# A change to a kernel

A Trainium2 kernel in raw Bass. Each change is traced through the code before it is run; then its result is given, and at the end why.

## The inputs

From the reference program:

~~~python
D_MODEL = 1024
BATCH = 1
SEQ = 1024
DEPTH = 2
N_A = max(1, DEPTH // 2)
N_B = DEPTH - N_A
D_RNN = 1280
RNN_BLOCKS = 10
RNN_BW = D_RNN // RNN_BLOCKS
CONV_WIDTH = 4
LRU_C = 8.0
N_HEADS = 8
QK_NOPE = 128
QK_ROPE = 64
V_DIM = 128
KV_RANK = 256
Q_RANK = 384
ROPE_THETA = 10000.0
Q_BLOCK = 128
ATTN_SCALE = (QK_NOPE + QK_ROPE) ** -0.5
EPS = 1e-6
DA_HEADS = 8
DA_HEAD_DIM = 64
DA_WIDTH = DA_HEADS * 2 * DA_HEAD_DIM
SSD_WIDTH = D_MODEL
SSD_HEAD_DIM = 64
SSD_HEADS = SSD_WIDTH // SSD_HEAD_DIM
SSD_GROUPS = 2
SSD_STATE = 128
SSD_CONV = 4
SSD_CHUNK = 128
SSD_CONV_DIM = SSD_WIDTH + 2 * SSD_GROUPS * SSD_STATE
SW_HEADS = 16
SW_KV_HEADS = 2
SW_GQ = SW_HEADS // SW_KV_HEADS
SW_HEAD_DIM = 64
SW_WIDTH = SW_HEADS * SW_HEAD_DIM
SW_KV_WIDTH = SW_KV_HEADS * SW_HEAD_DIM
WINDOW = 128
EPS_2 = 1e-5
N_EVEN = (DEPTH + 1) // 2
N_ODD = DEPTH // 2
EVEN_IN = 4 * DA_WIDTH + SSD_WIDTH + SSD_CONV_DIM + SSD_HEADS
ODD_IN = 2 * SW_WIDTH + 2 * SW_KV_WIDTH
def setup_inputs(seed=0):
    out = dict(first_inputs(seed))
    for name, value in second_inputs(seed + 1).items():
        if name != "x":
            out[name + "_2"] = value
    return out
def setup_inputs(seed=0):
    import zlib
    import numpy as np
    out = dict(_drawn_inputs(seed))
    spreads = {}
    factors = {'norm_a': 4.263,
     'b_rg': 8.0,
     'b_ig': 8.0,
     'norm_kv': 8.0,
     'kv_norm': 8.0,
     'norm_b': 8.0,
     'q_norm': 8.0,
     'norm_a_2': 2.871,
     'conv_b_a_2': 3.682,
     'ssd_norm_a_2': 4.879,
     'lambda_q1_a_2': 4.699,
     'lambda_k1_a_2': 8.0,
     'subln_a_2': 8.0,
     'norm_c_2': 8.0,
     'b_in_c_2': 5.678,
     'final_norm_2': 22.661,
     'd_skip_a_2': 7.371,
     'sinks_c_2': 36.39}
    for name, (base, spread) in spreads.items():
        noise = np.random.default_rng([zlib.crc32(name.encode()), seed]).standard_normal(out[name].shape)
        drawn = base * np.exp(spread * noise) if base else spread * noise
        out[name] = __import__('jax').numpy.asarray(drawn.astype(out[name].dtype))
    for name, factor in factors.items():
        out[name] = (out[name] * factor).astype(out[name].dtype)
    return out
~~~

## The kernel

This version passes the check below. Parts that the changes do not touch are left out, as marked.

~~~python
from contextlib import ExitStack
import numpy as np
import concourse.bass as bass
from concourse import mybir
from concourse.alu_op_type import AluOpType as ALU
F32 = mybir.dt.float32
F32R = mybir.dt.float32r
ACT = mybir.ActivationFunctionType
AX = mybir.AxisListType
P = 128
S = 1024
HALF = 512
D = 1024
DT = D // P
QT = S // P
QG = 2 * P
# ... lines 17 to 20 left out
DA_SCALE = 64.0 ** -0.5
LAMBDA_INIT = 0.2
SSD_HEADS, HD = 16, 64
CONV_TILES, Z_TILES = 12, 8
SW_PAIRS = 8
EPS1, EPS2 = 1e-6, 1e-5
# ... lines 27 to 34 left out
VEC, _at = {}, 0
for _n, _w in VEC_LAYOUT:
    VEC[_n] = _at
    _at += _w
VECS = _at
ROW_LAYOUT = [("a_log", 16), ("d_skip", 16), ("sinks", 16), ("lq1", 64), ("lk1", 64), ("lq2", 64),
              ("lk2", 64), ("slopes8", 16)]
ROW, _at = {}, 0
for _n, _w in ROW_LAYOUT:
    ROW[_n] = _at
    _at += _w
ROWS = _at
class Core:
# ... lines 48 to 51 left out
    def sem(self, name):
        return self.ctx.enter_context(self.nc.semaphore(name))
    def sems(self, prefix, names):
        s = {n: self.nc.alloc_semaphore(name=f"{prefix}_{n}") for n in names.split()}
        self.stage_sems += s.values()
        return s
# ... lines 58 to 62 left out
    def __init__(self, eng, sem, per=0, b=0):
        self.eng, self.sem, self.base, self.n = eng, sem, per * b, 0
# ... lines 65 to 68 left out
def bank(ap, n):
    return ap[:, n * HALF:(n + 1) * HALF]
def as_f32(ap):
    return ap.bitcast(F32)
# ... lines 73 to 75 left out
        self.before = (j0 + h) // 2 + (per // 2) * i
# ... lines 77 to 93 left out
def three_passes(pe, out, w_hi, w_lo, x_hi, x_lo, first, last):
    pe.matmul(out, w_hi, x_hi, start=first, stop=False)
    pe.matmul(out, w_hi, x_lo, start=False, stop=False)
    return pe.matmul(out, w_lo, x_hi, start=False, stop=last)
# ... lines 98 to 104 left out
        mm = three_passes(pe, bank(acc, n), k.w_hi_sb[:, t.slot, w], k.w_lo_sb[:, t.slot, w],
                          bank(k.xh[:, x0 + kt, :], n), bank(k.xl[:, x0 + kt, :], n), kt == 0, kt == kts - 1)
# ... lines 107 to 111 left out
        mm = multiply_part(pe, k, t, acc, kt, kts, wk0, x0)
    return mm
STATS = "ss v sd chain diag rb"
def stats_pe_sum(pe, k, s, b, ss, inv, squares_sum=None):
    sq = k.stat_sq if squares_sum is None else squares_sum
# ... lines 117 to 119 left out
        mm = pe.matmul(ss[:, t:t + 1], sq[:, t * P:(t + 1) * P], k.inv_col[:, inv:inv + 1],
                       start=True, stop=True)
# ... lines 122 to 125 left out
        mm = pe.matmul(bank(rb, n), k.ones[:, :], bank(k.stat_diag, n), start=True, stop=True)
# ... lines 127 to 130 left out
def stats_dve(dve, k, s, b, ss, eps):
    v, sd, r, u = (k.stat[:, n, :] for n in range(4))
    dve.wait_ge(s["ss"], b + 1)
    dve.tensor_scalar(v, ss[:, 0:QT], eps, None, ALU.add).then_inc(s["v"], 1)
    link = Link(dve, s["chain"], 5, b)
# ... lines 136 to 194 left out
def squares(k, prefix, src_tile, tiles):
    nc = k.nc
    s = k.sems(prefix, "one sum")
    with ExitStack() as c:
        sq = c.enter_context(nc.sbuf_tensor(prefix + "_sq", [P, 2, S], F32))
# ... lines 200 to 273 left out
def project_scratch(k, prefix, y0, kts, with_squares):
# ... lines 275 to 278 left out
    with ExitStack() as c:
        raw = c.enter_context(nc.sbuf_tensor(prefix + "_raw", [P, 4, S], F32))
        sq = c.enter_context(nc.sbuf_tensor(prefix + "_sq", [P, 2, S], F32))
# ... lines 282 to 340 left out
def project_long(k, prefix, y0, kts):
# ... lines 342 to 345 left out
    with ExitStack() as c:
        raw = c.enter_context(nc.sbuf_tensor(prefix + "_raw", [P, 4, S], F32))
        sq = c.enter_context(nc.sbuf_tensor(prefix + "_sq", [P, 2, S], F32))
# ... lines 349 to 367 left out
        def _(pe):
            def output(i, o, begun):
                one, two = tiles(i, o)
                acc = k.acc[:, o, :]
                pe.wait_ge(k.w_lo[one.slot], one.before + 1)
                if begun:
                    pe.wait_ge(k.acc_free[two.slot], two.before - 1)
                for kt in range(DT):
                    if not begun and o == 0:
                        pe.wait_ge(s["lo"], kt + 1)
                    mm = multiply_part(pe, k, one, acc, kt, kts)
                mm.then_inc(k.tile_done[one.slot], 1)
                pe.wait_ge(k.w_lo[two.slot], two.before + 1)
                if not begun and o == 0:
                    pe.wait_ge(s["lo"], kts)
                for d in range(extra):
                    w = slice(d * P, (d + 1) * P)
                    for n in range(2):
                        mm = three_passes(pe, bank(acc, n), k.w_hi_sb[:, two.slot, w], k.w_lo_sb[:, two.slot, w],
                                          bank(x2h[:, d, :], n), bank(x2l[:, d, :], n), False, d == extra - 1)
                mm.then_inc(k.tile_done[two.slot], 1)
# ... lines 389 to 439 left out
        link(dve.scalar_tensor_tensor(out=p, in0=p, scalar=c, in1=w, op0=ALU.add, op1=ALU.mult))
    link(dve.scalar_tensor_tensor(out=p, in0=p, scalar=1.0, in1=u, op0=ALU.add, op1=ALU.mult))
    link(dve.tensor_scalar(p, p, 2.0, None, ALU.mult))
    link(dve.scalar_tensor_tensor(out=out, in0=x, scalar=0.0, in1=p, op0=ALU.max, op1=ALU.add))
# ... lines 444 to 465 left out
def rglru(k):
# ... lines 467 to 471 left out
    with ExitStack() as c:
        def sb(name, cols=S, dt=F32):
            return c.enter_context(nc.sbuf_tensor("rnn_" + name, [P, cols], dt))
# ... lines 475 to 515 left out
        def _(act):
            with act.Fori(0, iters) as i:
                for q in range(2):
                    b = 2 * i + q
                    tx, tgate, tr, tnext = (Tile(j0, 3 * q + h, per, i) for h in range(4))
# ... lines 521 to 548 left out
        def _(dve):
            dve.memset(u[:, 0:3], 0.0).then_inc(s["edge"], 1)
            dve.wait_ge(s["edge"], 1)
            with dve.Fori(0, iters) as i:
                for q in range(2):
                    b = 2 * i + q
                    tx, tgate, tr, tnext = (Tile(j0, 3 * q + h, per, i) for h in range(4))
# ... lines 556 to 688 left out
def mla_gates(k, ckv, cq):
# ... lines 690 to 693 left out
    with ExitStack() as c:
        tg = c.enter_context(nc.sbuf_tensor("mlag_tg", [P, S], F32))
        g = c.enter_context(nc.sbuf_tensor("mlag_g", [P, 2, S], F32))
        sq = c.enter_context(nc.sbuf_tensor("mlag_sq", [P, 2, S], F32))
# ... lines 698 to 782 left out
def mla_heads(k, ka, kb, rope, t12):
# ... lines 784 to 788 left out
    with ExitStack() as c:
        def sb(name, shape, dt=F32):
            return c.enter_context(nc.sbuf_tensor("mlah_" + name, shape, dt))
# ... lines 792 to 801 left out
        turned, out_v = k.acc[:, 1, 0:HALF], k.acc[:, 1, HALF:HALF + QG]
# ... lines 803 to 805 left out
        def heads(eng, head):
            with eng.Fori(0, MLA_HEADS // 2 - 1) as i:
                for par in range(2):
                    head(i, par, False)
            for par in range(2):
                head(MLA_HEADS // 2 - 1, par, par == 1)
# ... lines 812 to 977 left out
        def dve_max(dve, b, t):
            N = QT * b + t
            st = k.att[:, :, t % 2, 0:1]
# ... lines 981 to 984 left out
        def dve_norm(dve, b, t):
            N = QT * b + t
            st = k.att[:, :, t % 2, 0:1]
# ... lines 988 to 1065 left out
def differential_attention(k, tables):
# ... lines 1067 to 1072 left out
    with ExitStack() as c:
        def sb(name, shape, dt=F32):
            return c.enter_context(nc.sbuf_tensor("da_" + name, shape, dt))
# ... lines 1076 to 1083 left out
        turned, out_v = k.acc[:, 1, 0:HALF], k.acc[:, 1, HALF:HALF + QG]
# ... lines 1085 to 1093 left out
        def heads(eng, head):
            with eng.Fori(0, DA_HEADS - 1) as b:
                head(b, False)
            head(DA_HEADS - 1, True)
# ... lines 1098 to 1247 left out
        def _(act):
# ... lines 1249 to 1257 left out
            def head(b, last):
                for t in range(QT):
                    for m in range(2):
                        act.wait_ge(s["shifted"], 2 * (QT * b + t) + m + 1)
                        act.wait_ge(s["p"], QT * b + t)
                        act.activation(probs[m][:, 0:att_keys(t)], k.aux[:, m, 0:att_keys(t)], ACT.Exp,
                                       scale=DA_SCALE, bias=k.att[:, 1, t % 2, m:m + 1],
                                       accum_out=k.att[:, 2, t % 2, m:m + 1]).then_inc(s["exp"], 1)
# ... lines 1266 to 1314 left out
        def dve_max(dve, b, t, m):
            st = k.att[:, :, t % 2, m:m + 1]
# ... lines 1317 to 1322 left out
        def _(dve):
# ... lines 1324 to 1339 left out
            def head(b, last):
                for t in range(QT):
                    nk = att_keys(t)
                    st = k.att[:, :, t % 2, :]
# ... lines 1344 to 1394 left out
def ssd(k):
    with ExitStack() as outer:
        tab = outer.enter_context(k.nc.sbuf_tensor("ssd_tab", [P, QT, 5, SSD_HEADS], F32))
# ... lines 1398 to 1400 left out
def conv_tiles(k):
# ... lines 1402 to 1405 left out
    with ExitStack() as c:
# ... lines 1407 to 1410 left out
        def _(sp):
            with sp.Fori(0, iters) as i:
                for h in range(2):
                    load_ahead(sp, k, j0, h, 2, i)
                    sp.wait_ge(s["y"], 2 * i + h + 1)
                    sp.dma_start(k.g_dram[bass.ds(2 * i + h, 1)].rearrange("a p c -> (a p) c"), y[:, :]
                                 ).then_inc(s["stored"], 16)
            sp.wait_ge(s["stored"], 16 * CONV_TILES)
# ... lines 1419 to 1426 left out
        def _(act):
            with act.Fori(0, iters) as i:
                for h in range(2):
# ... lines 1430 to 1434 left out
                    act.activation(xc[:, :], k.acc[:, t.slot, :], ACT.Identity,
                                   scale=k.vec[:, bass.ds(VEC["conv_w2"] + 36 + b, 1)],
                                   bias=k.vec[:, bass.ds(VEC["conv_b2"] + b, 1)]).then_inc(k.acc_free[t.slot], 1)
                    act.wait_ge(s["taps"], 3 * b + 3)
                    act.activation(tg[:, :], xc[:, :], ACT.Tanh).then_inc(s["tanh"], 1)
        @block.vector
        def _(dve):
            dve.memset(u[:, 0:3], 0.0).then_inc(s["edge"], 1)
            dve.wait_ge(s["edge"], 1)
            with dve.Fori(0, iters) as i:
                for h in range(2):
# ... lines 1446 to 1453 left out
                    dve.wait_ge(s["tanh"], b + 1)
                    dve.wait_ge(s["stored"], 16 * b)
                    dve.scalar_tensor_tensor(out=y[:, :], in0=tg[:, :], scalar=1.0, in1=xc[:, :],
                                             op0=ALU.add, op1=ALU.mult).then_inc(s["y"], 1)
def step_sizes_and_z(k, tab):
# ... lines 1459 to 1462 left out
    s = k.sems("dt", "zero turned link mag e ea neg da cs diff exps csc cst stored stored0 stored1")
    with ExitStack() as c:
# ... lines 1465 to 1471 left out
        def by_chunk(ap):
            return ap.rearrange("p (c h) -> p c h", h=SSD_HEADS)
        def z_tile(i, h):
            return Tile(j0, 1 + h, 2, i)
        def rounds(eng, tile, between):
# ... lines 1477 to 1480 left out
            with eng.Fori(peeled, iters) as i:
# ... lines 1482 to 1484 left out
        def _(sp):
            def tile(i, h):
# ... lines 1487 to 1489 left out
                sp.dma_start(k.z_dram[bass.ds(2 * i + h, 1)].rearrange("a p c -> (a p) c"), z[:, h, :]
                             ).then_inc(s[f"stored{h}"], 16)
            def store_cs():
                sp.wait_ge(s["cst"], 1)
                sp.dma_start(k.cs_dram.rearrange("c (h l) -> (c h) l", l=P), cst).then_inc(s["stored"], 16)
            load_ahead(sp, k, j0, 0, 2, 0)
            rounds(sp, tile, {3: store_cs})
            sp.wait_ge(s["stored"], 16)
            for h in range(2):
                sp.wait_ge(s[f"stored{h}"], 16 * iters)
        @block.tensor
        def _(pe):
# ... lines 1502 to 1505 left out
            def turn_steps():
                pe.wait_ge(k.acc_free[t_dt.slot], t_dt.before + 1)
                for q in range(QT):
                    mm = pe.transpose(k.aux[:, 0, q * P:(q + 1) * P], raw[:, q * P:(q + 1) * P], k.ident[:, :])
                mm.then_inc(s["turned"], 1)
            def sums():
                pe.wait_ge(s["da"], 1)
                pe.matmul(k.aux[:, 1, 0:w], k.triu[:, :], da, start=True, stop=True)
                pe.matmul(k.aux[:, 1, HALF:HALF + w], k.ones[:, :], da, start=True, stop=True).then_inc(s["cs"], 1)
            def turn_sums():
                pe.wait_ge(s["csc"], 1)
                pe.transpose(k.aux[:, 0, 0:w], cs, k.ident[:, :]).then_inc(s["turned"], 1)
# ... lines 1518 to 1521 left out
        def _(act):
            def tile(i, h):
# ... lines 1524 to 1526 left out
                act.wait_ge(s[f"stored{h}"], 16 * i)
                act.activation(z[:, h, :], k.acc[:, t.slot, :], ACT.Copy).then_inc(k.acc_free[t.slot], 1)
            def exp_steps():
                act.wait_ge(s["mag"], 1)
                act.activation(e, mag, ACT.Exp, scale=-1.0).then_inc(s["e"], 1)
            def exp_sums():
                act.wait_ge(s["diff"], 1)
                act.activation(tab[:, :, 2, :], tab[:, :, 1, :], ACT.Exp).then_inc(s["exps"], 1)
                act.activation(tab[:, :, 3:5, :], tab[:, :, 3:5, :], ACT.Exp).then_inc(s["exps"], 1)
            split_hi(act, k, z_tile(0, 0))
            act.activation(a, k.row[:, ROW["a_log"]:ROW["a_log"] + SSD_HEADS], ACT.Exp).then_inc(s["ea"], 1)
            rounds(act, tile, {0: exp_steps, 3: exp_sums})
        @block.vector
        def _(dve):
            def tile(i, h):
                split_lo(dve, k, Tile(j0, 2 + h, 2, i))
            def steps():
                dve.wait_ge(s["turned"], 1)
                link = Link(dve, s["link"])
                link(dve.tensor_copy(by_chunk(x), k.aux[:, 0, :].rearrange("p (c h) -> p c h", h=P)[:, :, 0:SSD_HEADS]))
                softplus_front(link, dve, x, neg, mag).then_inc(s["mag"], 1)
                dve.wait_ge(s["e"], 1)
                softplus_back(link, dve, x, e, u, v, p, neg)
                link(dve.tensor_copy(tab[:, :, 0, :], by_chunk(neg)))
                dve.wait_ge(s["ea"], 1)
                link(dve.tensor_scalar(a, a, -1.0, None, ALU.mult))
                dve.tensor_tensor(by_chunk(da), by_chunk(neg), a.unsqueeze(1).to_broadcast([P, QT, SSD_HEADS]),
                                  ALU.mult).then_inc(s["da"], 1)
            def sums():
                dve.wait_ge(s["cs"], 1)
                dve.tensor_copy(cs, k.aux[:, 1, 0:w]).then_inc(s["neg"], 1)
                dve.wait_ge(s["neg"], 1)
                dve.tensor_copy(tab[:, :, 1, :], by_chunk(cs)).then_inc(s["csc"], 1)
                dve.tensor_copy(tab[:, :, 4, :], by_chunk(k.aux[:, 1, HALF:HALF + w])).then_inc(s["neg"], 1)
                dve.wait_ge(s["neg"], 2)
                dve.wait_ge(s["csc"], 1)
                dve.tensor_tensor(tab[:, :, 3, :], tab[:, :, 4, :], tab[:, :, 1, :], ALU.subtract).then_inc(s["diff"], 1)
            def copy_sums():
                dve.wait_ge(s["turned"], 2)
                dve.tensor_copy(cst, k.aux[:, 0, 0:w]).then_inc(s["cst"], 1)
            dve.memset(raw[:, :], 0.0).then_inc(s["zero"], 1)
            split_lo(dve, k, z_tile(0, 0))
            dve.wait_ge(k.tile_done[t_dt.slot], t_dt.before + 1)
            dve.wait_ge(s["zero"], 1)
            dve.tensor_scalar(raw[0:SSD_HEADS, :], k.acc[0:SSD_HEADS, t_dt.slot, :],
                              k.vec[0:SSD_HEADS, VEC["dt_bias"]:VEC["dt_bias"] + 1], None,
                              ALU.add).then_inc(k.acc_free[t_dt.slot], 1)
# ... lines 1574 to 1828 stand in the diff
    j0 = k.tile
    k.tile += 2 + 2 * SW_PAIRS
    s = k.sems("sw", "table dist kah kac kal kbc vtr vh vl qah qal dgh dgl graw tanh gate s_full top m shifted "
                     "sinkd exp sum rec p pt pth ptl pv y stored")
    with ExitStack() as c:
        def sb(name, shape, dt=F32R):
            return c.enter_context(nc.sbuf_tensor("sw_" + name, shape, dt))
        ka, kb = sb("ka", [P, 2, S]), sb("kb", [P, 2, S])
        qa = sb("qa", [P, 2, 2, S])
        vh, vl = sb("vh", [P, S]), sb("vl", [P, S])
        diag = sb("diag", [P, 2, 2, 2, P])
        pth, ptl = sb("pth", [P, 2, 2 * QG]), sb("ptl", [P, 2, 2 * QG])
        probs = sb("probs", [P, 2, 2, QG], F32)
        dist_r = sb("dist", [P, 2 * QG])
        g = sb("g", [P, S], F32)
        st = sb("st", [P, 2, 8, 2], F32)
        y, tg, vt = k.stat_sq, k.stat_diag, g
        block = c.enter_context(nc.Block())
        scores = [k.aux[:, 0, n * HALF:(n + 1) * HALF] for n in range(2)]
        turned, out_v = k.aux[:, 1, 0:HALF], k.aux[:, 1, HALF:HALF + QG]
        def q_tile(i, par):
            return Tile(j0, 2 + 2 * par, per, i)
        def g_tile(i, par):
            return Tile(j0, 3 + 2 * par, per, i)
        def rows(e):
            return slice(64 * e, 64 * e + 64)
        def pairs(eng, pair):
            with eng.Fori(0, iters - 1) as i:
                for par in range(2):
                    pair(i, par, False)
            for par in range(2):
                pair(iters - 1, par, par == 1)
        @block.sync
        def _(sp):
            sp.dma_start(y[:, 0:2 * QG], const[:, 768:1280]).then_inc(s["table"], 16)
            for h in range(4):
                load_ahead(sp, k, j0, h, per, 0)
            def pair(i, par, last):
# ... lines 1867 to 1871 left out
                dst = k.y_dram[p] if isinstance(p, int) else k.y_dram[bass.ds(p, 1)].rearrange("a p c -> (a p) c")
                sp.dma_start(dst, y[:, :]).then_inc(s["stored"], 16)
            pairs(sp, pair)
            sp.wait_ge(s["stored"], 16 * SW_PAIRS)
        def pe_scores(pe, p, par, n, t_q):
# ... lines 1877 to 1882 left out
            v = slice(0, QG) if n == 0 else slice(QG, 2 * QG)
            keys = slice(0, QG) if n == 0 else slice((n - 1) * P, (n + 1) * P)
            for e in range(2):
                out = scores[n % 2][:, e * QG:(e + 1) * QG]
# ... lines 1887 to 1893 left out
        def _(pe):
            for h in range(4):
# ... lines 1896 to 1899 left out
                if h == 1:
                    pe.wait_ge(k.acc_free[t.slot], t.before + 1)
                    for kt in range(QT):
                        mm = pe.transpose(k.aux[:, 0, kt * P:(kt + 1) * P], vt[:, kt * P:(kt + 1) * P], k.ident[:, :])
# ... lines 1904 to 1909 left out
            def pair(i, par, last):
                p = 2 * i + par
                nxt = (q_tile(i, par + 1), g_tile(i, par + 1))
                for n in range(QT):
# ... lines 1914 to 1916 left out
                    for kt in range(2):
                        for e in range(2):
                            at = kt * QG + e * P
                            mm = pe.transpose(turned[:, at:at + P], probs[:, n % 2, e, kt * P:(kt + 1) * P],
                                              k.ident[:, :])
# ... lines 1922 to 1933 left out
                    for kt in range(2):
                        v = slice((first + kt) * P, (first + kt + 1) * P)
# ... lines 1936 to 1944 left out
        def act_exp(act, p, n):
# ... lines 1946 to 1950 left out
            for e in range(2):
                act.activation(probs[:, n % 2, e, :], scores[n % 2][:, e * QG:(e + 1) * QG], ACT.Exp, scale=0.125,
                               bias=t[:, 2, e:e + 1], accum_out=t[:, 5, e:e + 1]).then_inc(s["exp"], 1)
            act.wait_ge(s["sinkd"], N + 1)
            act.activation(t[:, 4, :], t[:, 3, :], ACT.Exp).then_inc(s["exp"], 1)
        def act_queries(act, t, p, par):
            act.wait_ge(k.tile_done[t.slot], t.before + 1)
            for e in range(2):
                act.activation(qa[0:64, par, e, :], k.acc[rows(e), t.slot, :], ACT.Identity,
                               bias=k.vec[rows(e), bass.ds(VEC["b_q"] + p, 1)]).then_inc(s["qah"], 1)
        def act_slopes(act, p, par):
            for e in range(2):
                act.activation(diag[:, par, e, 0, :], k.ident[:, :], ACT.Copy,
                               scale=k.row[:, bass.ds(ROW["slopes8"] + 2 * p + e, 1)]).then_inc(s["dgh"], 1)
        def act_gate(act, t, p):
            act.wait_ge(k.tile_done[t.slot], t.before + 1)
            act.activation(g[:, :], k.acc[:, t.slot, :], ACT.Identity,
                           bias=k.vec[:, bass.ds(VEC["b_g"] + p, 1)]).then_inc(k.acc_free[t.slot], 1)
            act.wait_ge(k.acc_free[t.slot], t.before + 1)
            act.activation(tg[:, :], g[:, :], ACT.Tanh, scale=0.5).then_inc(s["tanh"], 1)
# ... lines 1971 to 2101 left out
def build(nc, stream, x_t, const, tables, vec, rows, out, y_dram, g_dram, z_dram, cs_dram, stop=99):
    with ExitStack() as ctx:
        k = Core(nc, ctx)
        k.stream, k.y_dram, k.g_dram, k.z_dram, k.cs_dram = stream, y_dram, g_dram, z_dram, cs_dram
        def sb(name, shape, dt=F32):
            return ctx.enter_context(nc.sbuf_tensor(name, shape, dt))
        k.resid = sb("resid", [P, DT, S])
        k.xh = sb("operand_hi", [P, DT, S], F32R)
        k.xl = sb("operand_lo", [P, DT, S], F32R)
# ... lines 2111 to 2113 left out
        k.vec = sb("vec", [P, VECS])
        k.row = sb("row", [P, ROWS])
        k.ident = sb("ident", [P, P])
        k.ident_r = sb("ident_r", [P, P], F32R)
        k.ones = sb("ones", [P, P])
        k.triu = sb("triu", [P, P])
# ... lines 2120 to 2127 left out
        k.stat_sq = sb("stat_sq", [P, S])
        k.stat_diag = sb("stat_diag", [P, S])
        k.acc = ctx.enter_context(nc.psum_tensor("acc", [P, 2, S], F32))
        k.aux = ctx.enter_context(nc.psum_tensor("aux", [P, 2, S], F32))
# ... lines 2132 to 2182 left out
def pack(x, norm_a, w_in_a, conv_w, conv_b, w_rg, b_rg, w_ig, b_ig, lru_lambda, w_out_a, norm_kv,
# ... lines 2184 to 2233 left out
    vec = np.zeros((P, VECS), np.float32)
# ... lines 2235 to 2239 left out
    row = np.zeros((1, ROWS), np.float32)
# ... lines 2241 to 2247 left out
def constants():
    p, j = np.arange(P)[:, None], np.arange(QG)[None]
    ident = np.eye(P)
# ... lines 2251 to 2262 left out
def kernel(**inputs):
    import concourse.bacc as bacc
    from concourse.bass_utils import run_bass_kernel_spmd
    stream, x_t, vec, rows = pack(**{n: np.asarray(a) for n, a in inputs.items()})
# ... lines 2267 to 2278 left out
~~~

## The check

Each version is built for the chip and then run in the instruction-level simulator with its race detector on. The run must end, and the outputs must be finite and agree with the reference within bounds. A version can fail by a data race, a semaphore race, a deadlock, NaN or inf, wrong values, a read of memory that it has not written, or a refusal by the build. The simulator fills memory that was never written with NaN and refuses most reads of bytes that still belong to an earlier tile. The race detector takes semaphore waits and drains, with what follows from them, as order. Queue order serves between TensorE's matmuls and transposes, except in the row-tile case below; on another engine it does not order a compute instruction's write after an earlier compute instruction's read, whatever the distance. It also counts as data races, when nothing orders them, two engines on one PSUM bank and 32-partition quadrant, reads included; two matmuls from different row tiles of one tiling mode into one bank and quadrant; and two Pool instructions in which different Q7 cores both read or both write the same 16 partitions, the cores being counted from each operand's start partition. A wait on an engine's compute instruction covers its earlier compute instructions. Most reads of SBUF or PSUM bytes last written under another tensor's name are refused, padding included.

## Change 1, to the kernel above

~~~diff
--- before.py
+++ after.py
@@ -1574,255 +1574,259 @@
             rounds(dve, tile, {0: steps, 3: lambda: (sums(), copy_sums())})
 def ssd_chunks(k, tab):
     nc = k.nc
-    s = k.sems("ssd", "in_x in_z in_c zero cur bch bcl tx tz tb cb xs tanh zs btokh btokl cbm xdt xdd xdth xddh "
-                      "xdtl xddl e1 e2 e g gh gl yo st yd h1 h hh hl xd y1 y2 y3 yy sq v sd rms yn yt y stored")
-    H8 = SSD_HEADS // 2
+    s = k.sems("ssd", "in_x0 in_x1 in_z in_c0 in_c1 tx tz tb cb xs btok tanh zs cbm xdt xdd e1 e2 e g hd h yo st yd y1 y2 xd y3 yy "
+                      "sq v sd rms yn turned yt stored")
+    last = QT - 1
     with ExitStack() as c:
         def sb(name, shape):
             return c.enter_context(nc.sbuf_tensor("ssd_" + name, shape, F32))
-        xbc, zc, e = sb("xbc", [P, CONV_TILES, P]), sb("zc", [P, Z_TILES, P]), sb("e", [P, SSD_HEADS, P])
-        xs, xdt, xdd, tz, zs, h, yy, yt = (sb(n, [P, S]) for n in "xs xdt xdd tz zs h yy yt".split())
-        cur = sb("cur", [P, 5, SSD_HEADS])
-        cbm = sb("cbm", [P, 2, P])
-        st = sb("st", [P, 5, 2])
+        xbc, e = sb("xbc", [P, 2, CONV_TILES, P]), sb("e", [P, 2, SSD_HEADS, P])
+        zc = sb("zc", [P, Z_TILES, P])
+        xs, xdt, xdd, h, hd, yt = (sb(n, [P, S]) for n in "xs xdt xdd h hd yt".split())
+        tz, zs = k.stat_sq, k.stat_diag
+        yy = sb("yy", [P, 2, S])
+        btok, cbm = sb("btok", [P, QG]), sb("cbm", [P, 2, P])
+        st = sb("st", [P, 2, 5, 2])
         block = c.enter_context(nc.Block())
-        gh, gl = (x[:, 0:2, :].rearrange("p a (h l) -> p (a h) l", l=P) for x in (k.xh, k.xl))
-        xdth, xdtl, xddh, xddl, hh, hl = (x[:, n, :] for n in (2, 3, 4) for x in (k.xh, k.xl))
-        bch, bcl = (x[:, 5, 0:HALF].rearrange("p (t l) -> p t l", l=P) for x in (k.xh, k.xl))
-        btokh, btokl = (x[:, 5, HALF:HALF + QG] for x in (k.xh, k.xl))
         px, pz, pb, po = k.acc[:, 0, :], k.acc[:, 1, :], k.aux[:, 0, :], k.aux[:, 1, :]
         def heads(ap):
             return ap.rearrange("p (h d) -> p h d", d=HD)
-        def head_col(n):
-            return cur[:, n, :].unsqueeze(2).to_broadcast([P, SSD_HEADS, HD])
-        def chunks(eng, chunk):
-            with eng.Fori(0, QT - 1) as b:
-                chunk(b, False)
-            chunk(QT - 1, True)
+        def head_col(b, n):
+            return tab[:, b, n, :].unsqueeze(2).to_broadcast([P, SSD_HEADS, HD])
+        def tokens(b):
+            return slice(b * P, (b + 1) * P)
         @block.sync
         def _(sp):
             def load_x(b):
-                sp.dma_start(xbc[:, :, :], k.g_dram.rearrange("t p s -> p t s")[:, :, bass.ds(b * P, P)]
-                             ).then_inc(s["in_x"], 16)
+                sp.dma_start(xbc[:, b % 2, :, :], k.g_dram.rearrange("t p s -> p t s")[:, :, tokens(b)]
+                             ).then_inc(s[f"in_x{b % 2}"], 16)
             def load_z(b):
-                sp.dma_start(zc[:, :, :], k.z_dram.rearrange("t p s -> p t s")[:, :, bass.ds(b * P, P)]
+                sp.dma_start(zc[:, :, :], k.z_dram.rearrange("t p s -> p t s")[:, :, tokens(b)]
                              ).then_inc(s["in_z"], 16)
             def load_c(b):
-                sp.dma_start(e[:, :, :].rearrange("p h l -> p (h l)"),
-                             k.cs_dram[bass.ds(b, 1)].to_broadcast([P, SSD_HEADS * P])).then_inc(s["in_c"], 16)
-            def chunk(b, last):
-                if not last:
-                    sp.wait_ge(s["cb"], b + 1)
-                    sp.wait_ge(s["bcl"], b + 1)
-                    load_x(b + 1)
-                    sp.wait_ge(s["tz"], b + 1)
-                    load_z(b + 1)
-                    sp.wait_ge(s["gl"], b + 1)
-                    load_c(b + 1)
-                sp.wait_ge(s["y"], b + 1)
-                sp.dma_start(k.y_dram[DT:2 * DT].rearrange("t p s -> p t s")[:, :, bass.ds(b * P, P)],
-                             yt[:, :].rearrange("p (t l) -> p t l", l=P)).then_inc(s["stored"], 16)
+                sp.dma_start(e[:, b % 2, :, :].rearrange("p h l -> p (h l)"),
+                             k.cs_dram[b:b + 1].to_broadcast([P, SSD_HEADS * P])).then_inc(s[f"in_c{b % 2}"], 16)
             load_x(0)
             load_c(0)
             load_z(0)
-            chunks(sp, chunk)
+            load_x(1)
+            load_c(1)
+            for b in range(QT):
+                if b < last:
+                    sp.wait_ge(s["tz"], b + 1)
+                    load_z(b + 1)
+                if b + 2 < QT:
+                    sp.wait_ge(s["cb"], b + 1)
+                    if b:
+                        sp.wait_ge(s["yo"], b)
+                    load_x(b + 2)
+                    sp.wait_ge(s["yd"], b + 1)
+                    load_c(b + 2)
+                if b:
+                    sp.wait_ge(s["yt"], b)
+                    sp.dma_start(k.y_dram[DT:2 * DT].rearrange("t p s -> p t s")[:, :, tokens(b - 1)],
+                                 yt[:, :].rearrange("p (t l) -> p t l", l=P)).then_inc(s["stored"], 16)
+            sp.wait_ge(s["yt"], QT)
+            sp.dma_start(k.y_dram[DT:2 * DT].rearrange("t p s -> p t s")[:, :, tokens(last)],
+                         yt[:, :].rearrange("p (t l) -> p t l", l=P)).then_inc(s["stored"], 16)
             sp.wait_ge(s["stored"], 16 * QT)
-        def pe_front(pe, b):
-            pe.wait_ge(s["in_x"], 16 * b + 16)
-            pe.wait_ge(s["y2"], b)
-            for t in range(8):
-                mm = pe.transpose(px[:, t * P:(t + 1) * P], xbc[:, t, :], k.ident[:, :])
-            mm.then_inc(s["tx"], 1)
-            pe.wait_ge(s["h"], b)
-            for g in range(2):
-                mm = pe.transpose(pb[:, g * P:(g + 1) * P], xbc[:, 8 + g, :], k.ident[:, :])
-            mm.then_inc(s["tb"], 1)
-            pe.wait_ge(s["bcl"], b + 1)
-            for g in range(2):
-                mm = three_passes(pe, pb[:, HALF + g * P:HALF + (g + 1) * P], bch[:, g, :], bcl[:, g, :],
-                                  bch[:, 2 + g, :], bcl[:, 2 + g, :], True, True)
-            mm.then_inc(s["cb"], 1)
         @block.tensor
         def _(pe):
-            def chunk(b, last):
+            def front(b):
+                x = xbc[:, b % 2, :, :]
+                pe.wait_ge(s[f"in_x{b % 2}"], 16 * (b // 2) + 16)
+                if b:
+                    pe.wait_ge(s["y2"], b)
+                for t in range(8):
+                    mm = pe.transpose(px[:, t * P:(t + 1) * P], x[:, t, :], k.ident[:, :])
+                mm.then_inc(s["tx"], 1)
+                if b:
+                    pe.wait_ge(s["h"], b)
+                for g in range(2):
+                    mm = pe.transpose(pb[:, g * P:(g + 1) * P], x[:, 8 + g, :], k.ident[:, :])
+                mm.then_inc(s["tb"], 1)
+                for g in range(2):
+                    mm = pe.matmul(pb[:, HALF + g * P:HALF + (g + 1) * P], x[:, 8 + g, :], x[:, 10 + g, :],
+                                   start=True, stop=True)
+                mm.then_inc(s["cb"], 1)
+            def turn_output(b):
+                pe.wait_ge(s["yn"], 2 * b + 2)
+                for t in range(8):
+                    mm = pe.transpose(pz[:, t * P:(t + 1) * P], yy[:, b % 2, t * P:(t + 1) * P], k.ident[:, :])
+                mm.then_inc(s["turned"], 1)
+            front(0)
+            for b in range(QT):
+                x = xbc[:, b % 2, :, :]
                 pe.wait_ge(s["in_z"], 16 * b + 16)
-                pe.wait_ge(s["y"], b)
+                if b >= 2:
+                    pe.wait_ge(s["yt"], b - 1)
                 for t in range(8):
                     mm = pe.transpose(pz[:, t * P:(t + 1) * P], zc[:, t, :], k.ident[:, :])
                 mm.then_inc(s["tz"], 1)
-                pe.wait_ge(s["hl"], b)
-                pe.wait_ge(s["y1"], b)
-                for g in range(2):
-                    mm = three_passes(pe, bank(po, g), bch[:, 2 + g, :], bcl[:, 2 + g, :], bank(hh, g),
-                                      bank(hl, g), True, True)
-                mm.then_inc(s["yo"], 1)
-                pe.wait_ge(s["btokl"], b + 1)
-                pe.wait_ge(s["cbm"], b + 1)
-                pe.wait_ge(s["xddl"], b + 1)
-                for g in range(2):
-                    mm = three_passes(pe, bank(pb, g), btokh[:, g * P:(g + 1) * P], btokl[:, g * P:(g + 1) * P],
-                                      bank(xddh, g), bank(xddl, g), True, True)
-                mm.then_inc(s["st"], 1)
+                if b:
+                    pe.wait_ge(s["h"], b)
+                    if b >= 2:
+                        pe.wait_ge(s["y1"], b - 1)
+                    for g in range(2):
+                        mm = pe.matmul(bank(po, g), x[:, 10 + g, :], bank(h[:, :], g), start=True, stop=True)
+                    mm.then_inc(s["yo"], 1)
+                if b < last:
+                    pe.wait_ge(s["btok"], b + 1)
+                    pe.wait_ge(s["cbm"], b + 1)
+                    pe.wait_ge(s["xdd"], b + 1)
+                    for g in range(2):
+                        mm = pe.matmul(bank(pb, g), btok[:, g * P:(g + 1) * P], bank(xdd[:, :], g),
+                                       start=True, stop=True)
+                    mm.then_inc(s["st"], 1)
                 pe.wait_ge(s["xs"], b + 1)
-                pe.wait_ge(s["xdtl"], b + 1)
-                pe.wait_ge(s["gl"], b + 1)
+                pe.wait_ge(s["xdt"], b + 1)
+                pe.wait_ge(s["g"], b + 1)
                 for n in range(SSD_HEADS):
                     d = slice(n * HD, (n + 1) * HD)
-                    mm = three_passes(pe, px[:, d], gh[:, n, :], gl[:, n, :], xdth[:, d], xdtl[:, d], True, True)
+                    mm = pe.matmul(px[:, d], e[:, b % 2, n, :], xdt[:, d], start=True, stop=True)
                 mm.then_inc(s["yd"], 1)
-                if not last:
-                    pe_front(pe, b + 1)
-                pe.wait_ge(s["yn"], 2 * b + 2)
                 pe.wait_ge(s["zs"], b + 1)
-                for t in range(8):
-                    mm = pe.transpose(pz[:, t * P:(t + 1) * P], yy[:, t * P:(t + 1) * P], k.ident[:, :])
-                mm.then_inc(s["yt"], 1)
-            pe.wait_ge(s["zero"], 3)
-            pe_front(pe, 0)
-            chunks(pe, chunk)
-        def act_split_bc(act, b):
-            act.wait_ge(s["in_x"], 16 * b + 16)
-            act.wait_ge(s["yo"], b)
-            act.activation(bch, xbc[:, 8:12, :], ACT.Copy).then_inc(s["bch"], 1)
-        def act_decays(act, b):
-            ef = e[:, :, :].rearrange("p h l -> p (h l)")
-            act.wait_ge(s["e1"], b + 1)
-            act.activation(ef, ef, ACT.Relu, scale=-1.0).then_inc(s["e2"], 1)
-            act.wait_ge(s["e2"], b + 1)
-            act.activation(ef, ef, ACT.Exp, scale=-1.0).then_inc(s["e"], 1)
-        def act_by_token(act, b):
-            act.wait_ge(s["tx"], b + 1)
-            act.wait_ge(s["y3"], b)
-            act.activation(xs[:, :], px, ACT.Copy).then_inc(s["xs"], 1)
-            act.wait_ge(s["tb"], b + 1)
-            act.activation(btokh, pb[:, 0:QG], ACT.Copy).then_inc(s["btokh"], 1)
+                if b:
+                    turn_output(b - 1)
+                if b < last:
+                    front(b + 1)
+            pe.wait_ge(s["yt"], last)
+            turn_output(last)
         @block.scalar
         def _(act):
-            def chunk(b, last):
-                act.wait_ge(s["xdt"], b + 1)
-                act.activation(xdth, xdt[:, :], ACT.Copy).then_inc(s["xdth"], 1)
-                act.wait_ge(s["xdd"], b + 1)
-                act.activation(xddh, xdd[:, :], ACT.Copy).then_inc(s["xddh"], 1)
+            def decays(b):
+                ef = e[:, b % 2, :, :].rearrange("p h l -> p (h l)")
+                act.wait_ge(s["e1"], b + 1)
+                act.activation(ef, ef, ACT.Relu, scale=-1.0).then_inc(s["e2"], 1)
+                act.wait_ge(s["e2"], b + 1)
+                act.activation(ef, ef, ACT.Exp, scale=-1.0).then_inc(s["e"], 1)
+            def by_token(b):
+                act.wait_ge(s["tx"], b + 1)
+                if b:
+                    act.wait_ge(s["y3"], b)
+                act.activation(xs[:, :], px, ACT.Copy).then_inc(s["xs"], 1)
+                act.wait_ge(s["tb"], b + 1)
+                if b:
+                    act.wait_ge(s["st"], b)
+                act.activation(btok[:, :], pb[:, 0:QG], ACT.Copy).then_inc(s["btok"], 1)
+            by_token(0)
+            decays(0)
+            for b in range(QT):
                 act.wait_ge(s["tz"], b + 1)
-                act.wait_ge(s["zs"], b)
+                if b:
+                    act.wait_ge(s["zs"], b)
                 act.activation(tz[:, :], pz, ACT.Tanh, scale=0.5).then_inc(s["tanh"], 1)
-                act.wait_ge(s["g"], b + 1)
-                act.activation(gh, e[:, :, :], ACT.Copy).then_inc(s["gh"], 1)
-                if not last:
-                    act_split_bc(act, b + 1)
-                act.wait_ge(s["h"], b + 1)
-                act.activation(hh, h[:, :], ACT.Copy).then_inc(s["hh"], 1)
-                if not last:
-                    act_decays(act, b + 1)
+                if b < last:
+                    decays(b + 1)
+                    by_token(b + 1)
                 act.wait_ge(s["yy"], b + 1)
                 for g in range(2):
-                    act.activation(tz[:, g * HALF:(g + 1) * HALF], yy[:, g * HALF:(g + 1) * HALF], ACT.Square,
-                                   accum_out=st[:, 0, g:g + 1]).then_inc(s["sq"], 1)
-                if not last:
-                    act_by_token(act, b + 1)
+                    act.activation(tz[:, g * HALF:(g + 1) * HALF], yy[:, b % 2, g * HALF:(g + 1) * HALF], ACT.Square,
+                                   accum_out=st[:, b % 2, 0, g:g + 1]).then_inc(s["sq"], 1)
                 act.wait_ge(s["v"], b + 1)
-                act.activation(st[:, 2, :], st[:, 1, :], ACT.Sqrt).then_inc(s["sd"], 1)
-            act_split_bc(act, 0)
-            act_decays(act, 0)
-            act_by_token(act, 0)
-            chunks(act, chunk)
+                act.activation(st[:, b % 2, 2, :], st[:, b % 2, 1, :], ACT.Sqrt).then_inc(s["sd"], 1)
         @block.gpsimd
         def _(pool):
-            pool.wait_ge(s["zero"], 3)
-            with pool.Fori(0, QT) as b:
-                pool.wait_ge(s["cur"], b + 1)
+            d = k.row[:, ROW["d_skip"]:ROW["d_skip"] + SSD_HEADS].unsqueeze(2).to_broadcast([P, SSD_HEADS, HD])
+            for b in range(QT):
                 pool.wait_ge(s["xs"], b + 1)
-                pool.tensor_tensor(heads(xdt[:, :]), heads(xs[:, :]), head_col(0), ALU.mult).then_inc(s["xdt"], 1)
+                if b:
+                    pool.wait_ge(s["yd"], b)
+                pool.tensor_tensor(heads(xdt[:, :]), heads(xs[:, :]), head_col(b, 0), ALU.mult).then_inc(s["xdt"], 1)
                 pool.wait_ge(s["xdt"], b + 1)
-                pool.tensor_tensor(heads(xdd[:, :]), heads(xdt[:, :]), head_col(3), ALU.mult).then_inc(s["xdd"], 1)
-                d = k.row[:, ROW["d_skip"]:ROW["d_skip"] + SSD_HEADS].unsqueeze(2).to_broadcast([P, SSD_HEADS, HD])
-                pool.wait_ge(s["hl"], b)
-                pool.tensor_tensor(heads(h[:, :]), heads(h[:, :]), head_col(4), ALU.mult).then_inc(s["h1"], 1)
-                pool.wait_ge(s["xddh"], b + 1)
-                pool.tensor_tensor(xddl, xdd[:, :], as_f32(xddh), ALU.subtract).then_inc(s["xddl"], 1)
-                pool.wait_ge(s["xdt"], b + 1)
+                if b < last:
+                    if b:
+                        pool.wait_ge(s["st"], b)
+                    pool.tensor_tensor(heads(xdd[:, :]), heads(xdt[:, :]), head_col(b, 3), ALU.mult
+                                       ).then_inc(s["xdd"], 1)
+                if 0 < b < last:
+                    pool.wait_ge(s["h"], b)
+                    pool.tensor_tensor(heads(hd[:, :]), heads(h[:, :]), head_col(b, 4), ALU.mult).then_inc(s["hd"], 1)
                 pool.tensor_tensor(heads(xs[:, :]), heads(xs[:, :]), d, ALU.mult).then_inc(s["xd"], 1)
-        def dve_decays(dve, b):
-            dve.tensor_copy(cur[:, :, :], tab[:, bass.ds(b, 1), :, :].rearrange("p a n h -> p (a n) h")
-                            ).then_inc(s["cur"], 1)
-            dve.wait_ge(s["in_c"], 16 * b + 16)
-            dve.wait_ge(s["cur"], b + 1)
-            dve.tensor_tensor(e[:, :, :], e[:, :, :], cur[:, 1, :].unsqueeze(2).to_broadcast([P, SSD_HEADS, P]),
-                              ALU.subtract).then_inc(s["e1"], 1)
-        def dve_split_bc(dve, b):
-            dve.wait_ge(s["bch"], b + 1)
-            dve.tensor_tensor(bcl, xbc[:, 8:12, :], as_f32(bch), ALU.subtract).then_inc(s["bcl"], 1)
-        def dve_by_token(dve, b):
-            dve.wait_ge(s["btokh"], b + 1)
-            dve.tensor_tensor(btokl, pb[:, 0:QG], as_f32(btokh), ALU.subtract).then_inc(s["btokl"], 1)
-            dve.wait_ge(s["cb"], b + 1)
-            dve.tensor_tensor(cbm[:, :, :], pb[:, HALF:HALF + QG].rearrange("p (g l) -> p g l", l=P),
-                              k.triu[:, :].unsqueeze(1).to_broadcast([P, 2, P]), ALU.mult).then_inc(s["cbm"], 1)
         @block.vector
         def _(dve):
-            def chunk(b, last):
-                by_group = e[:, :, :].rearrange("p (g h) l -> p g h l", g=2)
+            def differences(b):
+                dve.wait_ge(s[f"in_c{b % 2}"], 16 * (b // 2) + 16)
+                dve.tensor_tensor(e[:, b % 2, :, :], e[:, b % 2, :, :],
+                                  tab[:, b, 1, :].unsqueeze(2).to_broadcast([P, SSD_HEADS, P]),
+                                  ALU.subtract).then_inc(s["e1"], 1)
+            def causal(b):
+                dve.wait_ge(s["cb"], b + 1)
+                if b:
+                    dve.wait_ge(s["g"], b)
+                dve.tensor_tensor(cbm[:, :, :], pb[:, HALF:HALF + QG].rearrange("p (g l) -> p g l", l=P),
+                                  k.triu[:, :].unsqueeze(1).to_broadcast([P, 2, P]), ALU.mult).then_inc(s["cbm"], 1)
+            def output(b):
+                dve.wait_ge(s["turned"], b + 1)
+                if b:
+                    dve.wait_ge(s["stored"], 16 * b)
+                dve.tensor_tensor(yt[:, :].rearrange("p (t l) -> p t l", l=P), pz.rearrange("p (t l) -> p t l", l=P),
+                                  k.vec[:, VEC["ssd_norm"]:VEC["ssd_norm"] + DT].unsqueeze(2).to_broadcast([P, DT, P]),
+                                  ALU.mult).then_inc(s["yt"], 1)
+            differences(0)
+            causal(0)
+            for b in range(QT):
+                y = yy[:, b % 2, :]
+                by_group = e[:, b % 2, :, :].rearrange("p (g h) l -> p g h l", g=2)
                 dve.wait_ge(s["e"], b + 1)
                 dve.wait_ge(s["cbm"], b + 1)
-                dve.tensor_tensor(by_group, by_group, cbm[:, :, :].unsqueeze(2).to_broadcast([P, 2, H8, P]),
+                dve.tensor_tensor(by_group, by_group,
+                                  cbm[:, :, :].unsqueeze(2).to_broadcast([P, 2, SSD_HEADS // 2, P]),
                                   ALU.mult).then_inc(s["g"], 1)
-                dve.wait_ge(s["xdth"], b + 1)
-                dve.tensor_tensor(xdtl, xdt[:, :], as_f32(xdth), ALU.subtract).then_inc(s["xdtl"], 1)
                 dve.wait_ge(s["tanh"], b + 1)
+                if b:
+                    dve.wait_ge(s["yy"], b)
                 dve.scalar_tensor_tensor(out=zs[:, :], in0=tz[:, :], scalar=1.0, in1=pz,
                                          op0=ALU.add, op1=ALU.mult).then_inc(s["zs"], 1)
-                dve.wait_ge(s["gh"], b + 1)
-                dve.tensor_tensor(gl, e[:, :, :], as_f32(gh), ALU.subtract).then_inc(s["gl"], 1)
-                dve.wait_ge(s["h1"], b + 1)
-                dve.wait_ge(s["st"], b + 1)
-                dve.tensor_tensor(h[:, :], pb, h[:, :], ALU.add).then_inc(s["h"], 1)
-                dve.wait_ge(s["yo"], b + 1)
-                dve.tensor_tensor(heads(yy[:, :]), heads(po), head_col(2), ALU.mult).then_inc(s["y1"], 1)
-                dve.wait_ge(s["hh"], b + 1)
-                dve.tensor_tensor(hl, h[:, :], as_f32(hh), ALU.subtract).then_inc(s["hl"], 1)
-                if not last:
-                    dve.wait_ge(s["y1"], b + 1)
-                    dve.wait_ge(s["h1"], b + 1)
-                    dve_split_bc(dve, b + 1)
-                    dve_decays(dve, b + 1)
-                dve.wait_ge(s["y1"], b + 1)
+                if b < last:
+                    dve.wait_ge(s["st"], b + 1)
+                    if b:
+                        dve.wait_ge(s["hd"], b)
+                        dve.wait_ge(s["yo"], b)
+                        dve.tensor_tensor(h[:, :], pb, hd[:, :], ALU.add).then_inc(s["h"], 1)
+                    else:
+                        dve.tensor_copy(h[:, :], pb).then_inc(s["h"], 1)
+                if b:
+                    dve.wait_ge(s["yo"], b)
+                    if b >= 2:
+                        dve.wait_ge(s["turned"], b - 1)
+                    dve.tensor_tensor(heads(y), heads(po), head_col(b, 2), ALU.mult).then_inc(s["y1"], 1)
+                if b < last:
+                    differences(b + 1)
                 dve.wait_ge(s["yd"], b + 1)
-                dve.tensor_tensor(yy[:, :], px, yy[:, :], ALU.add).then_inc(s["y2"], 1)
-                dve.wait_ge(s["y2"], b + 1)
-                dve.wait_ge(s["xd"], b + 1)
-                dve.tensor_tensor(yy[:, :], yy[:, :], xs[:, :], ALU.add).then_inc(s["y3"], 1)
+                if b:
+                    dve.wait_ge(s["y1"], b)
+                    dve.tensor_tensor(y, px, y, ALU.add).then_inc(s["y2"], 1)
+                    dve.wait_ge(s["y2"], b + 1)
+                    dve.wait_ge(s["xd"], b + 1)
+                    dve.tensor_tensor(y, y, xs[:, :], ALU.add).then_inc(s["y3"], 1)
+                else:
+                    dve.tensor_copy(y, px).then_inc(s["y2"], 1)
+                    dve.wait_ge(s["y2"], 1)
+                    dve.wait_ge(s["xd"], 1)
+                    dve.tensor_tensor(y, y, xs[:, :], ALU.add).then_inc(s["y3"], 1)
                 dve.wait_ge(s["y3"], b + 1)
                 dve.wait_ge(s["zs"], b + 1)
-                dve.scalar_tensor_tensor(out=yy[:, :], in0=yy[:, :], scalar=0.5, in1=zs[:, :],
+                dve.scalar_tensor_tensor(out=y, in0=y, scalar=0.5, in1=zs[:, :],
                                          op0=ALU.mult, op1=ALU.mult).then_inc(s["yy"], 1)
-                if not last:
-                    dve_by_token(dve, b + 1)
+                if b:
+                    output(b - 1)
+                if b < last:
+                    causal(b + 1)
                 dve.wait_ge(s["sq"], 2 * b + 2)
-                dve.tensor_scalar(st[:, 1, :], st[:, 0, :], 1.0 / HALF, EPS2, ALU.mult, ALU.add).then_inc(s["v"], 1)
+                v, sd, r, u = (st[:, b % 2, n, :] for n in range(1, 5))
+                dve.tensor_scalar(v, st[:, b % 2, 0, :], 1.0 / HALF, EPS2, ALU.mult, ALU.add).then_inc(s["v"], 1)
                 dve.wait_ge(s["sd"], b + 1)
                 link = Link(dve, s["rms"], 5, b)
-                r, u = st[:, 3, :], st[:, 4, :]
-                link(dve.reciprocal(r, st[:, 2, :]))
+                link(dve.reciprocal(r, sd))
                 link(dve.tensor_tensor(u, r, r, ALU.mult))
-                link(dve.tensor_tensor(u, u, st[:, 1, :], ALU.mult))
+                link(dve.tensor_tensor(u, u, v, ALU.mult))
                 link(dve.tensor_scalar(u, u, -0.5, 1.5, ALU.mult, ALU.add))
                 link(dve.tensor_tensor(r, r, u, ALU.mult))
                 for g in range(2):
-                    y_g = yy[:, g * HALF:(g + 1) * HALF]
+                    y_g = yy[:, b % 2, g * HALF:(g + 1) * HALF]
                     dve.tensor_scalar(y_g, y_g, r[:, g:g + 1], None, ALU.mult).then_inc(s["yn"], 1)
-                dve.wait_ge(s["yt"], b + 1)
-                dve.wait_ge(s["stored"], 16 * b)
-                dve.tensor_tensor(yt[:, :].rearrange("p (t l) -> p t l", l=P), pz.rearrange("p (t l) -> p t l", l=P),
-                                  k.vec[:, VEC["ssd_norm"]:VEC["ssd_norm"] + DT].unsqueeze(2).to_broadcast([P, DT, P]),
-                                  ALU.mult).then_inc(s["y"], 1)
-            dve.memset(h[:, :], 0.0).then_inc(s["zero"], 1)
-            dve.memset(as_f32(hh), 0.0).then_inc(s["zero"], 1)
-            dve.memset(as_f32(hl), 0.0).then_inc(s["zero"], 1)
-            dve.wait_ge(s["zero"], 3)
-            dve_split_bc(dve, 0)
-            dve_decays(dve, 0)
-            dve_by_token(dve, 0)
-            chunks(dve, chunk)
+            output(last)
 def window_attention(k, const):
     nc = k.nc
     per, iters = 4, SW_PAIRS // 2
~~~

### Trace

1. Hunks in order.
- Semaphore list: splits in_x and in_c by parity; drops zero, cur, bch/bcl and the hi/lo names; adds btok, hd, turned, yt.
- Buffers: xbc [P,2,12,P] and e [P,2,16,P] double; yy and st double; btok, hd are new; tz, zs move to k.stat_sq, k.stat_diag; the k.xh/k.xl views go.
- Sync: unrolled loop, x and c loads two ahead, stores one chunk late.
- PE: single fp32 matmuls replace three_passes; front(b+1) and turn_output(b-1) sit at the end of trip b.
- ACT, Pool, DVE: Python loops; state update skipped at the last chunk; h copied at b=0.
- PSUM: px = acc[:,0] (2 banks), pz = acc[:,1], pb = aux[:,0], po = aux[:,1].

2. Space. Old per partition: xbc 6144, zc 4096, e 8192, eight [P,S] 32768, cbm 1024, small: about 52.6 KB. New: xbc 12288, e 16384, zc 4096, six [P,S] 24576, yy 8192, btok 1024, cbm 1024, st 80: 67664 bytes. Growth is about 15 KB. project_long's printed tensors are raw 16384 and sq 8192; the window stage holds ka, kb 16384, qa 16384, vh/vl 8192, diag 4096, pth/ptl 8192, probs 4096, dist 2048, g 4096, st 128: 63.6 KB. ssd additionally has tab, 8*5*16*4 = 2560 bytes, so 70224 bytes beside that 63.6 KB. Is there room? The persistent tensors shown include resid, xh, xl 98304, stat_sq and stat_diag 8192, plus weights in unprinted lines 2111-2113. The total cannot be formed from the printed lines; mla_heads' size is unprinted too. This stays a residual risk.

3. stat_sq/stat_diag: are they busy? Window attention uses them as y and tg in its own stage; stages are separate Blocks. Bytes are written by ACT (tz) and DVE (zs) before any read. Same tensor name, so no foreign-name read.

4. Sync trace. load_x(0)->slot 0, load_x(1)->slot 1; increments per parity 16 each. Trip 0: wait tz>=1, load_z(1); wait cb>=1, load_x(2) into slot 0. Readers of slot 0: the transposes and cb matmul of front(0), and po matmul of chunk 0, which is skipped at b=0. cb>=1 covers earlier PE work. Trip b>=1: cb>=b+1 and yo>=b. yo is incremented from b=1, so yo = b after chunk b's po matmul. Right. load_c(b+2): yd>=b+1, the last reader of e[b%2]; ACT and DVE accesses precede it through g. in_x0 reaches 32 only by load 2, issued after cb>=1, which follows PE's wait for 16: ordered. in_c0's waiter is DVE differences; load_c(2) is after yd 1, after g, after e1(0). Closed. in_z: load_z(b+1) after tz b+1, which follows the wait for 16(b+1).

5. stored: increments from successive stores on one semaphore. DVE output(b) waits 16*b before writing yt; store b is issued after yt>=b+1, so after stored=16b was seen. One in flight. Sync trip b stores b-1 with yt>=b; the final one waits yt>=8. Total 128 = 16*QT.

6. PE, trip 0: front(0): tx, tb, cb=1. Trip 0: in_z 16, transposes into pz, tz=1; no yo; b<last: btok>=1, cbm>=1, xdd>=1, pb matmuls into both banks of aux0, st=1. Overwritten pb contents: bank 0 was tokens (read by ACT, btok), bank 1 CB (read by DVE, cbm). Closed. xs>=1, xdt, g, then yd into px; xs waited for ACT's px read. zs>=1; front(1): in_x1 16; y2>=1 (DVE has read px); h>=1 (DVE has read pb). Good.

7. PE trip 1: in_z 32; pz overwritten by tz(1): zs>=1 was waited, covering ACT's tanh(0) and DVE's zs(0). h>=1; po matmul, yo=1. st(1): btok 2, cbm 2, xdd 2. yd(1). zs>=2, turn_output(0): yn>=2, pz rewritten after zs(1), turned=1. front(2). Trip 2: yt>=1 before pz; y1>=1 before po. y1 begins at b=1, so y1>=b-1 means chunk b-1's read. Good. Trip 7: yo; h>=7 (h increments at b=0..6, seven). No st. yd(7). turn_output(6), then yt>=7, turn_output(7): zs>=8 was waited. Good.

8. front at b=7: h>=7 available. Chunk 7's pb: tokens and CB; btok(7) is copied though unused: ACT waits st>=7; st rises at b=0..6: seven. Closed.

9. Bank collisions. ACT reads pb[:,0:256] in bank 0 after tb, while PE writes cb into columns 512..767, bank 1. Different banks. DVE's cbm reads bank 1 after cb. ACT's tanh and DVE's zs both read pz: zs waits tanh. DVE's y2 reads px after yd; ACT reads px after tx(b+1), which is after y2(b+1). px yd writes by PE wait xs. DVE y1 reads po; only PE writes it. h reads pb after st; ACT's btok is before st. output reads pz after turned; the next PE write waits yt. Does tz(b) at trip b need yt>=b-1 for turn_output(b-2)? turn_output(b-2) ran at trip b-1: yes. Closed.

10. ACT WAR. xs rewritten: y3>=b in by_token(b), covering Pool's xd(b-1) through DVE's xd wait. At b=0, none. tz rewritten by tanh: zs>=b orders DVE's read; sq writes tz(b) after yy(b), itself after zs(b+1 count). ACT tanh(b+1) writes tz after ACT's own square(b) wrote tz: same-engine WAW. Is that ordered? ACT waits v>=b+1 after the squares, and v follows sq 2b+2. Closed. st sq accum slot b%2: reads by DVE of b-2 are ordered via yy(b).

11. btok: ACT writes after st>=b. e: Relu waits e1; Exp waits e2; in place. DVE's by_group waits e. differences(b+1) waits in_c. cbm overwritten in causal(b+1): g>=b+1; PE does not read cbm. Closed.

12. Pool: xdt(b) waits yd>=b. xdd waits xdt b+1, st>=b. hd for b=1..6: waits h>=b, six increments. hd written by Pool while DVE read hd for b-1: h>=b covers it. hd count: at DVE b, hd>=b; Pool at b=1 yields 1. Right. xs in place: does xd order against the xdt read? Pool waits xdt>=b+1. Closed. hd of the old state vs h: DVE at b writes h after yo>=b (PE read) and hd>=b (Pool read). Good. The Q7 broadcast operands start at partition 0: same core per partition.

13. Deadlock on DVE order, trip 0: differences(0), causal(0), g, zs needs tanh(0), tz(0): PE has it. h waits st(1): needs xdd, btok, cbm. differences(1): in_c1. yd(0): needs g. y2, xd, y3, yy. causal(1): cb>=2: front(1) needs y2>=1, h>=1, zs: fine. sq: ACT order is tanh(0), decays(1) needing e1(2) from differences(1), by_token(1) needing tx(2), y3>=1, tb, st>=1, then yy>=1. All precede. Trip 1: y1, output(0) after yy(1): turned 1 needs yn 2 (trip 0 end) and zs 2. causal(2) needs front(2): y2>=2, h>=2, issued before output(0). Fine. SP: trip b waits tz b+1, cb, yo, yd b+1 then yt b. load_z(b+1) sits in trip b after trip b-1's yt>=b-1, all earlier. Trip 7: output(6), then output(7) needs turned 8, needing yt>=7 and yn 16. Closed.

14. yy slot: at b>=2 DVE writes y after turned>=b-1 (turn_output(b-2)). ACT square(b-2) read is ordered by sq. At b=1 y1 writes the fresh slot. zs rewritten waits yy>=b. yn reads y_g after yy: through sq; PE reads after yn 2b+2. Link's r last write feeds tensor_scalar; Link waits in unprinted lines, unchanged in form with 5 per b; link covers the last too, as previously used.

15. Same-engine RAW: output(0) reading, y1 then differences: independent. Values: tab is from step_sizes, a previous Block; Pool and PE read tab directly, tab slices 0,1,2,3,4 match the old cur columns. Decay: h = pb + hd, equals old; at b=0 h zero: yo contribution zero. fp32 matmul replaces three products, at least as precise. px matmul moving width 64 and stationary e [P,P] fp32 match. Legal; xdt fp32 tile matches e.

16. Neighbours: writing y_dram and later readers of k.xh: y operand loads overwrite xh anyway in project; nothing printed reads xh left by ssd. Old xh/xl views were scratch.

17. Forecast: no ordering fault found. The riskiest access is load_x(b+2) into a slot still read by the po matmul, closed by `sp.wait_ge(s["yo"], b)`; the unsummed SBUF growth of about 15 KB remains the main doubt. The version should pass.

Verdict before the run: it passes the check (chance of passing: 82 in 100).

### Result

The version passed the check. It also gave the right result on a Trainium2 chip.

## Why change 1 passed

A near version failed with a semaphore race:

~~~text
SemaphoreRace: PE (I-9530) waits for semaphore $131 ssd_in_x >= 16, which can be met by SP (I-9462) (incremented it to 16) and also by SP (I-9465) (incremented it to 32): on hardware the wait may pass after either.
~~~

From that version to this one:

~~~diff
--- before.py
+++ after.py
@@ -1575,5 +1575,5 @@
 def ssd_chunks(k, tab):
     nc = k.nc
-    s = k.sems("ssd", "in_x in_z in_c tx tz tb cb xs btok tanh zs cbm xdt xdd e1 e2 e g hd h yo st yd y1 y2 xd y3 yy "
+    s = k.sems("ssd", "in_x0 in_x1 in_z in_c0 in_c1 tx tz tb cb xs btok tanh zs cbm xdt xdd e1 e2 e g hd h yo st yd y1 y2 xd y3 yy "
                       "sq v sd rms yn turned yt stored")
     last = QT - 1
@@ -1600,5 +1600,5 @@
             def load_x(b):
                 sp.dma_start(xbc[:, b % 2, :, :], k.g_dram.rearrange("t p s -> p t s")[:, :, tokens(b)]
-                             ).then_inc(s["in_x"], 16)
+                             ).then_inc(s[f"in_x{b % 2}"], 16)
             def load_z(b):
                 sp.dma_start(zc[:, :, :], k.z_dram.rearrange("t p s -> p t s")[:, :, tokens(b)]
@@ -1606,5 +1606,5 @@
             def load_c(b):
                 sp.dma_start(e[:, b % 2, :, :].rearrange("p h l -> p (h l)"),
-                             k.cs_dram[b:b + 1].to_broadcast([P, SSD_HEADS * P])).then_inc(s["in_c"], 16)
+                             k.cs_dram[b:b + 1].to_broadcast([P, SSD_HEADS * P])).then_inc(s[f"in_c{b % 2}"], 16)
             load_x(0)
             load_c(0)
@@ -1635,5 +1635,5 @@
             def front(b):
                 x = xbc[:, b % 2, :, :]
-                pe.wait_ge(s["in_x"], 16 * b + 16)
+                pe.wait_ge(s[f"in_x{b % 2}"], 16 * (b // 2) + 16)
                 if b:
                     pe.wait_ge(s["y2"], b)
@@ -1747,5 +1747,5 @@
         def _(dve):
             def differences(b):
-                dve.wait_ge(s["in_c"], 16 * b + 16)
+                dve.wait_ge(s[f"in_c{b % 2}"], 16 * (b // 2) + 16)
                 dve.tensor_tensor(e[:, b % 2, :, :], e[:, b % 2, :, :],
                                   tab[:, b, 1, :].unsqueeze(2).to_broadcast([P, SSD_HEADS, P]),
~~~

The riskiest place is the pair of prefetched loads. SP issues `load_x(0)`, `load_c(0)`, `load_z(0)`, `load_x(1)`, `load_c(1)` with no wait between them, so two loads of a kind are in flight.

The near version put both x loads on `in_x`. Its message says the PE wait for 16 can be met by SP I-9462 (to 16) and I-9465 (to 32), likely `load_x(0)` and `load_x(1)`. The Trainium skill gives the chip's side: each DMA adds its 16 piecemeal, so two DMAs in flight on one semaphore can satisfy a wait before the first has landed. `in_c` had the same form; the message does not name it.

Here `.then_inc(s[f"in_x{b % 2}"], 16)` gives each slot its own count, and PE waits for `16 * (b // 2) + 16`. The second increment of `in_x0`, from `load_x(2)`, follows SP's `sp.wait_ge(s["cb"], b + 1)`, and `cb` follows PE's wait for 16. `load_c(2)` follows `yd`, which follows `g` and so the wait in `differences(0)`. `in_z` may stay single because the next z load waits for `tz`.

The earlier kernel kept one `in_x`, protected because `load_x(b + 1)` waited for `cb` and `bcl` of chunk b.

The trace in hindsight. Step 4 decided it: it followed `in_x0` to 32 and `in_c0` to the second load and found each behind the earlier wait. Step 17 ranked slot reuse as riskiest; the near version's run shows that the shared semaphore was a real danger too.

Two false steps. Step 1 lists `yt` among the added semaphores; the old list already had `yt`, and it is `y` that was dropped, with `yt` now signalled by DVE and `turned` by PE. Step 15 says "Pool and PE read tab directly". The readers are Pool (`head_col(b, 0)`, 3, 4) and DVE (`tab[:, b, 1, :]`, `head_col(b, 2)`); no PE operand is in `tab`.

Step 2's space total, step 14's `Link` waits and step 16's use of `k.xh` after this stage rested on left-out lines. The pass settles the space doubt and shows no fault from the other two; the chip run also gave the right result.

To carry over. When a change starts a second DMA before the first is waited for, and a wait counts only one of them, check that each buffer slot has its own semaphore, and that the next increment of that semaphore is ordered after the previous wait, or after the increments which that wait counts.
